# A change to a kernel

A Trainium2 kernel in Tile for eight cores. Each change is traced through the code before it is run; then its result is given, and at the end why.

## The inputs

From the reference program:

~~~python
D_MODEL = 1024
BATCH = 1
SEQ = 512
DEPTH = 2
GRID_W = 64
GLA_HEADS = 4
GLA_DK = 64
GLA_DV = 128
GLA_RANK = 16
GLA_TAU = 16.0
GLA_CHUNK = 64
NA_HEADS = 8
NA_DH = 64
WIN_H = 8
WIN_W = 16
Q_BLOCK_W = 16
K_BLOCK_W = 32
N_EXPERTS = 32
N_GROUPS = 4
EXPERTS_PER_GROUP = N_EXPERTS // N_GROUPS
TOP_K = 2
D_EXPERT = 512
MOE_BLOCK = 128
GLA_QK_W = GLA_HEADS * GLA_DK
GLA_V_W = GLA_HEADS * GLA_DV
NA_W = NA_HEADS * NA_DH
MIX_W = GLA_V_W + NA_W
IN_W = 2 * GLA_QK_W + 2 * GLA_V_W + 2 * GLA_RANK + 3 * NA_W
EPS = 1e-6
NEG = -1e30
kernel_name = "hybrid_gla_natten_grouped_moe_encoder"
_drawn_inputs = setup_float32
def setup_float32(seed: int = 0) -> dict:
    key = jax.random.key(0)
    ks = jax.random.split(key, 20)
    nrm = lambda k, s: jax.random.normal(k, s, jnp.float32)
    D = D_MODEL
    return {
        "x": nrm(ks[0], (BATCH, SEQ, D)),
        "c": nrm(ks[1], (BATCH, D)),
        "w_ada": nrm(ks[2], (DEPTH, D, 6 * D)) * (0.5 * D ** -0.5),
        "b_ada": nrm(ks[3], (DEPTH, 6 * D)) * 0.02,
        "attn_norm": 1.0 + 0.05 * nrm(ks[4], (DEPTH, D)),
        "ffn_norm": 1.0 + 0.05 * nrm(ks[5], (DEPTH, D)),
        "w_in": nrm(ks[6], (DEPTH, D, IN_W)) * D ** -0.5,
        "gla_gate_w": nrm(ks[7], (DEPTH, 2, GLA_RANK, GLA_QK_W)) * GLA_RANK ** -0.5,
        "gla_gate_b": 0.1 * nrm(ks[8], (DEPTH, 2, GLA_QK_W)),
        "gla_out_norm": 1.0 + 0.05 * nrm(ks[9], (DEPTH, GLA_DV)),
        "na_q_norm": 1.0 + 0.05 * nrm(ks[10], (DEPTH, NA_DH)),
        "na_k_norm": 1.0 + 0.05 * nrm(ks[11], (DEPTH, NA_DH)),
        "na_rpb": 0.02 * nrm(ks[12], (DEPTH, NA_HEADS, 2 * WIN_H - 1, 2 * WIN_W - 1)),
        "w_out": nrm(ks[13], (DEPTH, MIX_W, D)) * MIX_W ** -0.5,
        "router_w": nrm(ks[14], (D, N_EXPERTS)) * D ** -0.5,
        "router_b": 0.01 * nrm(ks[15], (N_EXPERTS,)),
        "w1": nrm(ks[16], (DEPTH, N_EXPERTS, D, D_EXPERT)) * D ** -0.5,
        "w3": nrm(ks[17], (DEPTH, N_EXPERTS, D, D_EXPERT)) * D ** -0.5,
        "w2": nrm(ks[18], (DEPTH, N_EXPERTS, D_EXPERT, D)) * D_EXPERT ** -0.5,
    }
def setup_float32(seed=0):
    import zlib
    import numpy as np
    out = dict(_drawn_inputs(seed))
    spreads = {}
    factors = {'na_q_norm': 8.0, 'na_k_norm': 4.388, 'na_rpb': 8.0}
    for name, (base, spread) in spreads.items():
        noise = np.random.default_rng([zlib.crc32(name.encode()), seed]).standard_normal(out[name].shape)
        drawn = base * np.exp(spread * noise) if base else spread * noise
        out[name] = __import__('jax').numpy.asarray(drawn.astype(out[name].dtype))
    for name, factor in factors.items():
        out[name] = (out[name] * factor).astype(out[name].dtype)
    return out
def setup_inputs():
    return {k: jnp.asarray(v).astype(jnp.bfloat16) for k, v in setup_float32(0).items()}
~~~

## The kernel

This version passes the check below. Parts that the changes do not touch are left out, as marked.

~~~python
import numpy as np
import ml_dtypes
import concourse.bass as bass
from concourse import mybir
F32 = mybir.dt.float32
BF = mybir.dt.bfloat16
U16 = mybir.dt.uint16
FP = mybir.dt.float16
ACTF = mybir.ActivationFunctionType
ALU = mybir.AluOpType
AX = mybir.AxisListType
RG = [list(range(8))]
C = 64
I32 = mybir.dt.int32
EPS = 1e-6
NEG = -1e30
BLK = [0, 8, 24, 32]
def input_shard_spec():
    eight = ("core_a", "core_b", "hbm")
    return {
        "gla_gate_w": (None, None, None, ("core_a", "core_b")),
        "gla_gate_b": (None, None, ("core_a", "core_b")),
        "na_rpb": (None, eight, None, None),
        "w1": (None, eight, None, None),
        "w3": (None, eight, None, None),
        "w2": (None, eight, None, None),
    }
def _consts():
    t = np.arange(128)
    a, b = t[:, None], t[None, :]
    cols = {}
    cols["ident"] = (a == b)
    cols["anti"] = (a + b == 127)
    cols["trif"] = ((a <= b).astype(np.float32) - (a <= 63)) / 16
    cols["trib"] = ((a >= b).astype(np.float32) - (a >= 64)) / 16
    cols["ef"] = (a > b) / 16
    cols["eb"] = (a < b) / 16
    cols["scf"] = np.stack([np.ones(128), t <= 63], 1) / 16
    cols["scb"] = np.stack([np.ones(128), t >= 64], 1) / 16
    same = (a // 64) == (b // 64)
    cols["bd64"] = same / 64
    cols["bones"] = same
    cols["btri"] = same & (a < b)
    cols["ones"] = np.ones((128, 128))
    cols["mkb"] = a > b
    cols["iota"] = np.broadcast_to(np.arange(1, 2 * C + 1)[None], (128, 2 * C))
    cols["thr"] = np.broadcast_to(64 * np.arange(7)[None], (128, 7))
    cols["i04"] = np.broadcast_to(np.arange(4)[None], (128, 4))
    m = np.zeros((128, 3, 8, 32), np.float32)
    for ty, n in enumerate([0, 1, 3]):
        q = 16 * n + np.arange(16)
        cs = np.clip(q - 8, 0, 48)
        kc = BLK[n] + np.arange(32)
        ok = (kc[None] >= cs[:, None]) & (kc[None] < cs[:, None] + 16)
        mm = np.where(ok, 0.0, NEG)
        for p in range(128):
            m[127 - p, ty] = mm[8 * (p // 64) + p % 8][None]
    cols_nam = m.reshape(128, 768)
    off, arrs, o = {}, [], 0
    for k, v in cols.items():
        v = np.asarray(v, np.float32)
        off[k] = (o, o + v.shape[1])
        o += v.shape[1]
        arrs.append(v)
    nam = np.asarray(cols_nam, np.float32).astype(ml_dtypes.bfloat16)
    return np.concatenate(arrs, 1).astype(ml_dtypes.bfloat16), off, nam
DUMP = None
def kernel(tc, ins, outs):
    nc = tc.nc
    pid = nc.sync.partition_id()
    pe, act, dve, pool, sp = nc.tensor, nc.scalar, nc.vector, nc.gpsimd, nc.sync
    from contextlib import ExitStack
    st = ExitStack()
    with st:
        EN = mybir.EngineType
# ... lines 76 to 81 left out
        def T(shape, dt=F32, tag=None, bufs=None, name=None):
            return sb.tile(list(shape), dt, tag=tag or name, name=name or tag, bufs=bufs)
        def PS(name="b", dt=F32):
            return ps.tile([128, 512 if dt == F32 else 1024], dt, tag="b", name=name)
        def dump(nm, ap):
            if DUMP is not None and nm in DUMP:
                dd = nc.dram_tensor("d_" + nm, list(ap.shape), ap.dtype)
                sp.dma_start(out=dd[tuple(slice(None) for _ in ap.shape)], in_=ap)
        def mm(out, lhsT, rhs, start, stop, **kw):
            return pe.matmul(out, lhsT, rhs, start=start, stop=stop, skip_group_check=True, **kw)
        wmz = T([128, 128], BF, name="wmz")
        dve.memset(wmz[:], 0.0)
        wps = pw.tile([128, 512], F32, name="wps")
        def warm(n):
            for _ in range(n):
                mm(wps[:].rearrange("p (a c) -> p a c", a=4), wmz[:], wmz[:].unsqueeze(1).to_broadcast([128, 4, 128]), True, True)
        carr, coff, namarr = _consts()
        cdram = nc.inline_tensor(carr, name="kconsts")
        namd = nc.inline_tensor(namarr, name="knam")
        cst = T([128, carr.shape[1]], BF, name="cst")
        bcol = T([128, 96], F32, name="bcol")
        def CC(k):
            return cst[:, coff[k][0]:coff[k][1]]
        ident, ones = CC("ident"), CC("ones")
        def gate(dma, on):
            tc.add_manual_dep(dma.ins, on.ins.name, mybir.DependencyInfo(mybir.DependencyClass.Sync, mybir.DependencyReason.DATA), reason="load order")
        pend, hist, win = [], [], [0]
        def ld(out, in_):
            d = sp.dma_start(out=out, in_=in_)
            while pend:
                gate(d, pend.pop())
            if win[0]:
                if len(hist) >= win[0]:
                    gate(d, hist[-win[0]])
                hist.append(d)
            return d
        def after(inst):
            pend[:] = [inst]
        zt = T([16, 64], BF, name="zt")
        pool.memset(zt[:], 0.0)
        rpb = [nc.dram_tensor(f"rpbpad{l}", [16, 64], BF) for l in range(2)]
        xtok = T([128, 4, 1024], BF, tag="g8", bufs=4, name="xtok")
        def load_wada(l, part):
            n, off = ((256, 0), (512, 2048))[part]
            w = T([128, 8, n], BF, tag=f"wada{part}")
            src = ins["w_ada"][l].rearrange("(p k) c -> p k c", p=128)
            for h in range(2 + 2 * part):
                q = 4 - 2 * part
                ld(w[:, q * h:q * h + q], src[:, q * h:q * h + q, bass.ds(pid * n + off, n)])
            return w
        def load_fm1(l, w):
            src = ins["w_in"][l].rearrange("(k p) c -> p k c", p=128)
            w["fm"] = T([128, 8, 3, 128], BF, tag="wfm")
            ld(w["fm"][:, :, 1, 0:64], src[:, :, bass.ds(pid * 64 + 1568, 64)])
            ld(w["fm"][:, :, 1, 64:128], src[:, :, bass.ds(pid * 64 + 2080, 64)])
        def load_win_a(l, split=False):
            w = {}
            src = ins["w_in"][l].rearrange("(k p) c -> p k c", p=128)
# ... lines 140 to 151 left out
        def load_win_b(l, w, between=lambda: None):
            src = ins["w_in"][l].rearrange("(k p) c -> p k c", p=128)
            hg = (pid // 2) * 64
            if "fm" not in w:
                load_fm1(l, w)
            ld(w["zv"][:, :, 128:192], src[:, :, bass.ds(pid * 64 + 512, 64)])
            ld(w["zv"][:, :, 192:256], src[:, :, bass.ds(hg + 256, 64)])
            between()
            ld(w["fm"][:, :, 0, 0:64], src[:, :, bass.ds(hg, 64)])
            ld(w["fm"][:, :, 2, 0:64], src[:, :, bass.ds(pid * 64 + 1024, 64)])
            ld(w["fm"][:, :, 2, 64:128], src[:, :, bass.ds(pid * 64 + 2592, 64)])
        def dup_win(w):
            pool.tensor_copy(w["fm"][:, :, 0, 64:128], w["zv"][:, :, 192:256])
        def load_wout(l):
            big = T([128, 4, 4, 1024], BF, tag="w2b", name="wout")
            w = big[:, 0:2].rearrange("p a k c -> p (a k) c")
            for h in range(2):
                src = ins["w_out"][l, h * 512:(h + 1) * 512].rearrange("(s p) c -> p s c", p=64)
                for g in range(4):
                    ld(w[h * 64:h * 64 + 64, 2 * g:2 * g + 2], src[:, 2 * g:2 * g + 2])
            return w
        def load_mats(l, ws, *which, hs=(0, 4)):
            for e, i in which:
                nm = ("w1", "w3", "w2")[i]
                n = (8, 8, 4)[i]
                if nm not in ws:
                    ws[nm] = T([128, 4, n, 4096 // n], BF, tag=nm + "b", name=nm)
                src = ins[nm][l, e].rearrange("(k p) c -> p k c", p=128)
                for h in range(*hs):
                    q = n // 4
                    ld(ws[nm][:, e, q * h:q * h + q], src[:, q * h:q * h + q])
        def ldx(t, eng):
            eng.dma_start(out=xtok[:, t], in_=ins["x"][0].rearrange("(t p) f -> p t f", p=128)[:, t])
# ... lines 185 to 201 left out
            def __init__(self, outs_, n):
                self.st = ExitStack()
                self.cc = self.st.enter_context(tc.collective(replica_groups=RG, shared_outs=outs_, sems=n))
                self.i, self.q = 0, []
            def send(self, out, in_, **kw):
                sem = self.cc.sems[self.i]
                self.i += 1
                inc = self.cc.remote_dma_broadcast_einops(out, in_, remote_sem=sem, **kw)
                self.q.append((sem, inc, out))
                return len(self.q) - 1
            def wait(self, j):
                sem, inc, out = self.q[j]
                self.cc.wait_inc(sem, inc, acquire=[out])
            def close(self):
                self.st.close()
        dum = T([1, 8], F32, name="dum")
        def tick():
            return pool.memset(dum[:], 0.0)
# ... lines 220 to 225 left out
        PT = T([128, 3, 512], BF, name="PT")
# ... lines 227 to 236 left out
        def sq_act(t, lo, hi, c):
            junk = T([128, 1024], BF, tag="f2", bufs=8, name="junk")
            act.activation(junk[:, lo:hi], xtok[:, t, lo:hi], ACTF.Square, accum_out=ss4[:, c:c + 1])
        def sq_dve(t, lo, hi, c):
            junk = T([128, 1024], BF, tag="f2", bufs=8, name="junk")
            dve.scalar_tensor_tensor(junk[:, lo:hi], xtok[:, t, lo:hi], 1.0, xtok[:, t, lo:hi], ALU.mult, ALU.mult, accum_out=ss4[:, c:c + 1])
# ... lines 243 to 246 left out
        def xnorm(t):
            return dve.tensor_scalar(xn[:, t], xtok[:, t], rs4[:, t:t + 1], None, ALU.mult)
# ... lines 249 to 254 left out
        def mod_mv(l, w, part, cp=dve.tensor_copy):
            n = (2, 4)[part]
            mp = PS("mp")
            for k in range(8):
                for j in range(n):
                    mm(mp[:, j:j + 1], w[:, k, j * 128:(j + 1) * 128], cact[:, k:k + 1], k == 0 and j == 0, k == 7)
            ms = T([128, n], F32, tag=f"modsend{part}", bufs=2)
            return ms, cp(ms[:], mp[:, 0:n])
        def mod_half(mp, w, k0, k1):
            for k in range(k0, k1):
                for j in range(4):
                    mm(mp[:, j:j + 1], w[:, k, j * 128:(j + 1) * 128], cact[:, k:k + 1], k == 0 and j == 0, k == 7)
        MODP = dict(repeat="R p j -> S p R j")
        def mod_post(l, part, mod):
            n = (2, 4)[part]
            mv = mod[:].rearrange("p r j -> p (r j)")
            o = 48 * l + 16 * part
            dve.tensor_tensor(mv, mv, bcol[:, o:o + 8 * n], ALU.add)
            return mv
        def mod_a(l, mod):
            mv = mod_post(l, 0, mod)
            s1 = T([128, 8], F32, tag="s1", bufs=2)
            dve.scalar_tensor_tensor(s1[:], mv[:, 8:16], 1.0, vcol[:, 8 * l:8 * l + 8], ALU.add, ALU.mult)
            return dict(sh1=mv[:, 0:8], s1=s1)
        def mod_b(l, mod, d):
            mv = mod_post(l, 1, mod)
            d.update(g1=mv[:, 0:8], sh2=mv[:, 8:16], sc2=mv[:, 16:24], g2=mv[:, 24:32])
        def mod_c(l, d):
            s2 = T([128, 8], F32, tag="s2", bufs=2)
            dve.scalar_tensor_tensor(s2[:], d["sc2"], 1.0, vcol[:, 16 + 8 * l:24 + 8 * l], ALU.add, ALU.mult)
            wr = T([128, 8, 32], F32, tag="wr", bufs=1)
            pool.tensor_tensor(wr[:], rw32[:], s2[:].unsqueeze(2).to_broadcast([128, 8, 32]), ALU.mult)
            cp = PS("cp")
            for k in range(8):
                mm(cp[0:64, 0:32], d["sh2"][:, k:k + 1].to_broadcast([128, 64]), rw32[:, k, :], k == 0, k == 7)
            cvec = T([64, 32], F32, tag="cvec", bufs=2)
            dve.tensor_copy(cvec[:], cp[0:64, 0:32])
            d["s2"], d["wr"], d["cvec"] = s2, wr, cvec
        def prep_wz_a(w, mid=lambda: None):
            tp = PS("tp", BF)
            for k in range(8):
                pe.transpose(tp[0:32, k * 128:(k + 1) * 128], w["lf"][:, k, :], ident)
            mid()
            lt = T([32, 8, 128], BF, tag="f2", bufs=8, name="lt")
            act.copy(lt[:], tp[0:32, :].rearrange("p (k c) -> p k c", k=8))
            return lt
        def prep_wz_b(w, lt):
            zps = []
            for h in range(2):
                zp = PS("zp")
                for k in range(4):
                    mm(zp[:, k * 128:(k + 1) * 128], lt[:, 4 * h + k, :], w["gw"][:], True, True)
                zps.append(zp)
            return zps
        def prep_wz_c(w, zps, engs):
            for h in range(2):
                engs[h](w["zv"][:, 4 * h:4 * h + 4, 0:128], zps[h][:].rearrange("p (k c) -> p k c", k=4))
        hpt = [PS("hp", FP) for _ in range(4)]
        hps = [hpt[k // 2][:, (k % 2) * 512:(k % 2) * 512 + 512] for k in range(8)]
        def hp_t(t):
            for k in range(8):
                pe.transpose(hps[k][:, t * 128:t * 128 + 128], xn[:, t, k * 128:(k + 1) * 128], idh[:])
        sq_act(2, 0, 1024, 2)
        sq_dve(3, 0, 512, 3)
        act.activation(ce[:], cT[:], ACTF.Exp, scale=-1.0)
        dve.tensor_scalar(ce[:], ce[:], 1.0, None, ALU.add)
        dve.reciprocal(ce[:], ce[:])
# ... lines 322 to 325 left out
        xnorm(2)
        i_g = xnorm(3)
        hp_t(0)
        hp_t(1)
# ... lines 330 to 337 left out
        lt0 = prep_wz_a(win0)
        hp_t(2)
        hp_t(3)
        zps0 = prep_wz_b(win0, lt0)
        mod0 = mod_a(0, mda)
        after(ia)
        nam = T([128, 768], BF, tag="f2", bufs=8, name="nam")
        vrow2 = T([22, 128], BF, tag="h1", bufs=10, name="vrow2")
        def f_mid():
            ld(vrow2[16:18, 0:64], ins["na_q_norm"][:, :])
            ld(vrow2[16:18, 64:128], ins["na_k_norm"][:, :])
            ld(cst[:, 128:], cdram[:, 128:])
            ld(nam[:], namd[:, :])
        load_win_b(0, win0, f_mid)
        biasT = []
        for l in range(2):
            bt = T([128, 8, 64], BF, tag="h1", bufs=10, name="biasT")
            for b in range(2):
                base = rpb[l][0:1, 8 * b:8 * b + 1]
                src = bass.AP(base.tensor, base.offset, [[64, 8], [1, 8], [1, 512]])
                pool.dma_start(out=bt[64 * b:64 * b + 64].rearrange("p a c -> p (a c)"), in_=src)
            biasT.append(bt)
        ld(vrow2[0:16], ins["ffn_norm"][:, :].rearrange("l (k p) -> (l k) p", p=128))
        for h in range(2):
            ld(vrow2[18:22, 64 * h:64 * h + 64], ins["gla_out_norm"][:, :].rearrange("l (a d) -> (l a) d", a=2))
        xo_tok = T([64, 1024], BF, tag="f2", bufs=8, name="xo_tok")
        ld(xo_tok[:], ins["x"][0, bass.ds(pid * 64, 64), :])
        rwb = T([128, 8, 32], BF, tag="h1", bufs=10, name="rwb")
        ld(rwb[:], ins["router_w"][:, :].rearrange("(k p) e -> p k e", p=128))
        rbrow = T([1, 32], BF, name="rbrow")
        ld(rbrow[:], ins["router_b"][:].unsqueeze(0))
        wadab = [load_wada(0, 1)]
        win1 = {}
# ... lines 371 to 376 left out
        for k in range(8):
            if k in (0, 1, 7):
                act.activation(hT[:, k, :], hps[k], ACTF.Identity, bias=mod0["sh1"][:, k:k + 1], scale=mod0["s1"][:, k:k + 1])
            else:
                dve.tensor_scalar(hT[:, k, :], hps[k], mod0["s1"][:, k:k + 1], mod0["sh1"][:, k:k + 1], ALU.mult, ALU.add)
        prep_wz_c(win0, zps0, (act.copy, dve.tensor_copy))
# ... lines 383 to 385 left out
        xT0 = T([128, 8, 64], F32, tag="xT", bufs=2)
        for l in range(2):
            b2 = T([128, 3, 256], BF, name=f"biasM{l}")
            for ty in range(3):
                pool.tensor_tensor(b2[:, ty].rearrange("p (b k c) -> p k b c", b=4, k=8),
                                   biasT[l][:, :, [16, 8, 0][ty]:[16, 8, 0][ty] + 32].rearrange("p k (b c) -> p k b c", b=4),
                                   nam[:].rearrange("p (a k b c) -> p a k b c", a=3, k=8, b=4)[:, ty], ALU.add)
            biasT[l] = b2
        pool.tensor_copy(rw32[:], rwb[:])
        md = {}
        def gap0():
            mod_b(0, md[0], mod0)
            xp = PS("xp", BF)
            for k in range(8):
                pe.transpose(xp[:, k * 64:(k + 1) * 64], xo_tok[:, k * 128:(k + 1) * 128], ident[0:64, 0:64])
            act.copy(xT0[:], xp[:, 0:512].rearrange("p (k t) -> p k t", k=8))
            rbp = PS("rbp")
            mm(rbp[0:64, 0:32], ones[0:1, 0:64], rbrow[:], True, True)
            dve.tensor_copy(rbb[:], rbp[0:64, 0:32])
            warm(2)
            mod_c(0, mod0)
            warm(2)
        def gap1():
            warm(2)
            mod_b(1, md[1], mod1)
            mod_c(1, mod1)
            warm(4)
        def mixer(l, hT, w, bt, gap, hook, hook2):
            def fm(i, mid_=lambda: None, mid2=lambda: None):
                o = PS("fm")
                for k in ((0, 2, 1, 3, 4, 5, 7, 6) if l == 0 and i == 1 else range(8)):
                    rhs = hT[:, k, :]
                    if i >= 1:
                        rhs = rhs.rearrange("p (r b c) -> p b r c", r=8, b=8)
                    if k == 4:
                        mid_()
                    if k == 6 and i == 2:
                        mid2()
                    mm(o[:], w["fm"][:, k, i, :], rhs, k == 0, k == (6 if l == 0 and i == 1 else 7))
                return o
# ... lines 426 to 437 left out
            def zvt(t):
                o = zv[t // 2][:, (t % 2) * 256:(t % 2) * 256 + 256]
                for k in range(8):
                    mm(o, hT[:, k, t * 128:(t + 1) * 128], w["zv"][:, k, :], k == 0, False)
                mm(o[:, 0:128], ones[0:1, 0:128], w["gb"][:], False, True)
# ... lines 443 to 461 left out
            P = T([128, 4, 256], FP, tag="f2", bufs=8, name="Pna")
# ... lines 463 to 472 left out
            def pmax(h):
                dve.tensor_reduce(nmax[:, 2 * h:2 * h + 2], nas[h][:].rearrange("p (j k) -> p j k", j=2), AX.X, ALU.max, negate=True)
            def pexp(h):
                for j in range(2):
                    n = 2 * h + j
                    act.activation(P[:, n], nas[h][:, j * 256:(j + 1) * 256], ACTF.Exp, bias=nmax[:, n:n + 1], accum_out=nsum[:, n:n + 1])
            def pnorm(h):
                dve.reciprocal(nsum[:, 2 * h:2 * h + 2], nsum[:, 2 * h:2 * h + 2])
                for n in (2 * h, 2 * h + 1):
                    dve.tensor_scalar(P[:, n], P[:, n], nsum[:, n:n + 1], None, ALU.mult)
# ... lines 483 to 527 left out
            def ups():
                for c in range(4):
                    mm(upv[0:64, c, :], kh[:, c, 0, :], vk[:, c, 0, :], True, True)
                    mm(upv[64:128, 3 - c, :], kh[:, c, 1, :], vk[:, c, 0, :], True, True)
            ptp = PS("ptp", FP)
            def ptps():
                for i in range(8):
                    pe.transpose(ptp[:, i * 128:(i + 1) * 128], P[:, i // 2, 128 * (i % 2):128 * (i % 2) + 128], idh[:])
            ggp = fm(2, ups, ptps)
            U = T([128, 3, 64], F32, tag="U")
# ... lines 538 to 566 left out
            PT = T([128, 8, 128], FP, tag="f2", bufs=8, name="PTna")
# ... lines 568 to 589 left out
            i_s = act.copy(send[0:64, :, 0:64], og[0:64, :].rearrange("p (r t) -> p r t", r=8))
            ex.send(recv[:], send[:], rearrange="R p S f -> S p R f")
            hook2(tick())
            ex.wait(0)
# ... lines 594 to 596 left out
            gap()
            return recv
        def attn_out(l, recv, xT, mod, wout):
            rv = recv[0:64].rearrange("p (h a) f -> p h a f", a=2)
            sqr = T([64, 4, 2, 64], BF, tag="h1", bufs=10, name="sqr")
            act.activation(sqr[:, :, 0], rv[:, :, 0, 0:64], ACTF.Square)
# ... lines 603 to 607 left out
            for a in range(2):
                mm(sp4[0:64, 0:256], ones[0:64, 0:64], sqr[:, :, a, :], a == 0, a == 1)
            warm(4)
            s4 = T([64, 4, 64], F32, tag="h1", bufs=10, name="s4")
            rsqrt(nc, act, s4[:], sp4[0:64, 0:256].rearrange("p (h t) -> p h t", h=4), 1.0 / 128, 64 * EPS)
            for h in range(2):
                dve.tensor_tensor(rv[:, 2 * h:2 * h + 2, :, 0:64], rv[:, 2 * h:2 * h + 2, :, 64:128], s4[:, 2 * h:2 * h + 2].unsqueeze(2).to_broadcast([64, 2, 2, 64]), ALU.mult)
            x1 = T([128, 8, 64], F32, tag="xT", bufs=2)
            sq = T([128, 8, 64], BF, tag="h1", bufs=10, name="sqo")
            for h in range(2):
                if h == 0:
                    b0 = PS("wo")
                    bk = [b0[:, 64 * m:64 * m + 64] for m in range(4)]
                else:
                    b0, b1 = PS("wo"), PS("wo")
                    bk = [b0[:, 0:64], b0[:, 64:128], b1[:, 0:64], b1[:, 64:128]]
                for s, m in [(s, m) for s in range(4) for m in range(4)] + [(s, m) for p in (0, 2) for s in range(4, 8) for m in (p, p + 1)]:
                    mm(bk[m], wout[:, s, (4 * h + m) * 128:(4 * h + m + 1) * 128], recv[:, s, 0:64], s == 0 and (m == 0 or h == 1 and m == 2), s == 7)
                for m in range(4):
                    k = 4 * h + m
                    dve.scalar_tensor_tensor(x1[:, k], bk[m], mod["g1"][:, k:k + 1], xT[:, k], ALU.mult, ALU.add)
                    if m % 2:
                        act.activation(sq[:, k - 1:k + 1], x1[:, k - 1:k + 1], ACTF.Square)
            return x1, sq
        def ssum(sq, tok):
            p = PS("ssq")
            for k in range(8):
                mm(p[:, 0:64], ones, sq[:, k, :], k == 0, k == 7)
            if tok:
                for k in range(8):
                    mm(p[0:64, 64:65], sq[:, k, :], ones[:, 0:1], k == 0, k == 7)
            r = T([128, 65], F32, tag="rsd")
            n = 65 if tok else 64
            if tok:
                act.activation(r[:, 0:64], p[:, 0:64], ACTF.Ln, scale=1.0 / 1024, bias=EPS)
                act.activation(r[0:64, 64:65], p[0:64, 64:65], ACTF.Ln, scale=1.0 / 1024, bias=EPS)
                act.activation(r[0:64, 64:65], r[0:64, 64:65], ACTF.Exp, scale=-0.5)
                act.activation(r[:, 0:64], r[:, 0:64], ACTF.Exp, scale=-0.5)
            else:
                rsqrt(nc, act, r[:, 0:64], p[:, 0:64], 1.0 / 1024, EPS)
            return r
        def moe(l, x1, sq1, mod, ws, last, hook, mida, midb, mide, late, lasth):
            lp = PS("lp")
            r = None
            Gr = T([128, 8, 4], BF, tag="Gr")
            h2a = T([128, 8, 512], FP, tag="g8", bufs=4, name="h2all")
            ex = Exch([Gr[:], h2a[:]], 3)
            p, p2 = PS("ssq"), PS("ssq2")
            for h in range(2):
                for k in range(4 * h, 4 * h + 4):
                    mm(lp[0:64, 0:32], x1[:, k, :], mod["wr"][:, k, :], k == 0, k == 7)
                for k in range(4 * h, 4 * h + 4):
                    mm(p2[0:64, 0:1], sq1[:, k, :], ones[:, 0:1], k == 0, k == 7)
                for k in range(4 * h, 4 * h + 4):
                    mm(p[:, 0:64], ones, sq1[:, k, :], k == 0, k == 7)
            warm(5)
            r = T([128, 65], F32, tag="rsd")
            act.activation(r[0:64, 64:65], p2[0:64, 0:1], ACTF.Ln, scale=1.0 / 1024, bias=EPS)
            act.activation(r[0:64, 64:65], r[0:64, 64:65], ACTF.Exp, scale=-0.5)
            act.activation(r[:, 0:64], p[:, 0:64], ACTF.Ln, scale=1.0 / 1024, bias=EPS)
            act.activation(r[:, 0:64], r[:, 0:64], ACTF.Exp, scale=-0.5)
            rb = lambda a, b: r[:, 0:64].unsqueeze(1).to_broadcast([128, b - a, 64])
            h2 = T([128, 8, 64], FP, tag="h1", bufs=10, name="h2own")
            for a in (0, 4):
                pool.tensor_tensor(h2[:, a:a + 4], x1[:, a:a + 4], rb(a, a + 4), ALU.mult)
            lg = T([64, 32], F32, tag="lg")
            dve.scalar_tensor_tensor(lg[:], lp[0:64, 0:32], r[0:64, 64:65], mod["cvec"][:], ALU.mult, ALU.add)
            act.activation(lg[:], lg[:], ACTF.Exp, scale=-1.0)
            g4 = lambda ap: ap.rearrange("p (g e) -> p g e", g=4)
            dve.tensor_scalar(lg[:], lg[:], 1.0, None, ALU.add)
            dve.reciprocal(lg[:], lg[:])
            sel = T([64, 4, 8], F32, tag="sel")
            dve.tensor_tensor(sel[:], g4(lg[:]), g4(rbb[:]), ALU.add)
            m8 = T([64, 4, 8], F32, tag="m8")
            for g in range(4):
                dve.max(m8[:, g], sel[:, g])
            gs = T([64, 4], F32, tag="gs")
            gm = T([64, 1], F32, tag="gm")
            dve.tensor_tensor(gs[:], m8[:, :, 0], m8[:, :, 1], ALU.add)
            dve.tensor_reduce(gm[:], gs[:], AX.X, ALU.max)
            dve.tensor_scalar(gs[:], gs[:], gm[:], 1e30, ALU.is_lt, ALU.mult)
            dve.tensor_tensor(gs[:], gs[:], m8[:, :, 1], ALU.add)
            mk = T([64, 4, 8], F32, tag="mk")
            dve.tensor_tensor(mk[:], sel[:], gs[:].unsqueeze(2).to_broadcast([64, 4, 8]), ALU.is_ge)
            gsum = T([64, 1], F32, tag="gsum")
            dve.scalar_tensor_tensor(mk[:], mk[:], 1.0, g4(lg[:]), ALU.mult, ALU.mult, accum_out=gsum[:])
            dve.reciprocal(gsum[:], gsum[:])
            G = T([128, 32], BF, tag="G")
            for h in range(2):
                i_g = dve.tensor_scalar(G[64 * h:64 * h + 64], mk[:].rearrange("p g e -> p (g e)"), gsum[:], None, ALU.mult)
            dump(f"G{l}", G[:])
            tp = PS("tkp", FP)
            for k in range(8):
                h, j = k // 4, k % 4
                pe.transpose(tp[64 * h:64 * h + 64, j * 128:(j + 1) * 128], h2[:, k, :], idh[:])
            ht = T([128, 512], FP, tag="h1", bufs=10, name="htok")
            act.copy(ht[:], tp[:, 0:512])
            ex.send(Gr[:], G[:], rearrange="R p (S e) -> S p R e")
            ex.send(h2a[:, :, 0:256], ht[:, 0:256], repeat="R p f -> S p R f")
            ex.send(h2a[:, :, 256:512], ht[:, 256:512], repeat="R p f -> S p R f")
            i_g = tick()
            ex.wait(0)
            ex.wait(1)
            ex.wait(2)
            ex.close()
            mida()
            msk = T([128, 32], BF, tag="msk")
            hook(i_g)
            dve.tensor_scalar(msk[:], Gr[:].rearrange("p r e -> p (r e)"), 0.0, None, ALU.is_gt)
            rk = PS("rk")
            mm(rk[:, 0:32], CC("btri"), msk[:], True, False)
            for d in range(1, 8):
                mm(rk[:, 4 * d:32], CC("bones"), msk[:, 0:32 - 4 * d], False, d == 7)
            for R in range(8):
                mm(rk[:, 64:68], CC("bones"), msk[:, 4 * R:4 * R + 4], False, R == 7)
            r1 = T([128, 32, 2], FP, tag="r1")
            dve.scalar_tensor_tensor(r1[:], rk[:, 0:32].unsqueeze(2).to_broadcast([128, 32, 2]), 1.0,
                                     msk[:].unsqueeze(2).to_broadcast([128, 32, 2]), ALU.add, ALU.mult)
            P = T([128, 8, 4, C], BF, tag="g8", bufs=4, name="P")
            iov = CC("iota").rearrange("p (c b) -> p c b", b=2).unsqueeze(1)
            def onehot(q):
                pq = P[:, 2 * q:2 * q + 2].rearrange("p r e (c b) -> p (r e) c b", b=2)
                dve.tensor_tensor(pq, iov[:, :, 0:C // 2].to_broadcast([128, 8, C // 2, 2]),
                                  r1[:, 8 * q:8 * q + 8, :].unsqueeze(2).to_broadcast([128, 8, C // 2, 2]), ALU.is_equal)
            onehot(0)
            cnt = T([128, 4], F32, tag="cnt")
            cmx = T([128, 1], F32, tag="cmx")
            hot = T([128, 4], F32, tag="hot")
            hix = T([128, 2], F32, tag="hix")
            hii = T([128, 2], I32, tag="hii")
            ovr = T([128, 4], F32, tag="ovr")
            r4 = T([128, 8, 2], BF, tag="r4")
            r4e = T([128, 8, 2, 4], BF, tag="r4e")
            g4 = T([64, 8], BF, tag="g4")
            g4e = T([64, 8, 4], BF, tag="g4e")
            hbc = hot[:].unsqueeze(1)
            dve.scalar_tensor_tensor(cnt[:], CC("i04"), 0.125, rk[:, 64:68], ALU.mult, ALU.add)
            onehot(1)
            dve.tensor_reduce(cmx[:], cnt[:], AX.X, ALU.max)
            onehot(2)
            dve.tensor_scalar(hot[:], cnt[:], cmx[:], None, ALU.is_ge)
            onehot(3)
            dve.tensor_tensor(r4e[:], r1[:].rearrange("p (r e) b -> p r b e", e=4), hbc.unsqueeze(1).to_broadcast([128, 8, 2, 4]), ALU.mult)
            dve.tensor_reduce(r4[:], r4e[:], AX.X, ALU.add)
            P4 = T([128, 8, C], BF, tag="h1", bufs=10, name="P4")
            dve.tensor_tensor(P4[:].rearrange("p r (c b) -> p r c b", b=2), iov[:, :, C // 2:C].to_broadcast([128, 8, C // 2, 2]),
                              r4[:].unsqueeze(2).to_broadcast([128, 8, C // 2, 2]), ALU.is_equal)
            dve.scalar_tensor_tensor(r4e[:, 0, 0, :], hot[:], 1.0, CC("i04"), ALU.mult, ALU.mult, accum_out=hix[:, 0:1])
            dve.scalar_tensor_tensor(ovr[:], hot[:], -float(C), cnt[:], ALU.mult, ALU.add)
            dve.tensor_reduce(hix[:, 1:2], ovr[:], AX.X, ALU.max)
            dve.tensor_copy(hii[:], hix[:])
            midb()
            PG = T([64, 32, C], BF, tag="g8", bufs=4, name="PG")
            PG4 = T([64, 8, C], BF, tag="h1", bufs=10, name="PG4")
            pool.tensor_tensor(PG[:], P[0:64].rearrange("p r e c -> p (r e) c"),
                               Gr[0:64].rearrange("p r e -> p (r e)").unsqueeze(2).to_broadcast([64, 32, C]), ALU.mult)
            pool.tensor_tensor(g4e[:], Gr[0:64], hot[0:64].unsqueeze(1).to_broadcast([64, 8, 4]), ALU.mult)
            def ptrans():
                for ti in range(2):
                    tp = PS("ptt", BF)
                    for R in range(8):
                        pe.transpose(tp[:, R * 64:R * 64 + 64], PG[:, 4 * R + 2 * ti:4 * R + 2 * ti + 2, :].rearrange("p e c -> p (e c)"), ident[0:64, 0:64])
                    (dve.tensor_copy, act.copy)[ti](PT[:, ti], tp[:, 0:512])
            def ptrans4():
                tp = PS("ptt", BF)
                for R in range(8):
                    pe.transpose(tp[0:64, R * 64:R * 64 + 64], PG4[:, R, :], ident[0:64, 0:64])
                act.copy(PT[0:64, 2], tp[0:64, 0:512])
            def ada(eng, out, k, in_):
                s_, b_ = mod["s2"][:, k:k + 1], mod["sh2"][:, k:k + 1]
                if eng is act:
                    act.activation(out[:, k], in_, ACTF.Identity, bias=b_, scale=s_)
                else:
                    dve.tensor_scalar(out[:, k], in_, s_, b_, ALU.mult, ALU.add)
            XT = T([128, 8, 4 * C], FP, tag="g8", bufs=4, name="XT")
            for g in range(2):
                A, B = PS("gA"), PS("gB")
                for i in range(2):
                    j = 2 * g + i
                    for R in range(8):
                        mm(A[:, 256 * i:256 * i + 256], h2a[0:64, R, j * 128:(j + 1) * 128], P[0:64, R].rearrange("p e c -> p (e c)"), R == 0, R == 7)
                        mm(B[:, 256 * i:256 * i + 256], h2a[64:128, R, j * 128:(j + 1) * 128], P[64:128, R].rearrange("p e c -> p (e c)"), R == 0, R == 7)
                for i in range(2):
                    ada(act, XT, 2 * g + i, A[:, 256 * i:256 * i + 256])
                    ada(dve, XT, 2 * g + i + 4, B[:, 256 * i:256 * i + 256])
            dve.tensor_reduce(g4[:], g4e[:], AX.X, ALU.add)
            pool.tensor_tensor(PG4[:], P4[0:64], g4[:].unsqueeze(2).to_broadcast([64, 8, C]), ALU.mult)
            XT4 = T([128, 8, C], FP, tag="h1", bufs=10, name="XT4")
            A, B = PS("gA"), PS("gB")
            for j in range(4):
                for R in range(8):
                    mm(A[:, C * j:C * j + C], h2a[0:64, R, j * 128:(j + 1) * 128], P4[0:64, R], R == 0, R == 7)
                    mm(B[:, C * j:C * j + C], h2a[64:128, R, j * 128:(j + 1) * 128], P4[64:128, R], R == 0, R == 7)
            for j in range(4):
                ada(act, XT4, j, A[:, C * j:C * j + C])
                ada(dve, XT4, j + 4, B[:, C * j:C * j + C])
            def silu(h1, h3, n, p, sg=None, hm=None):
                if sg is None:
                    sg = T([128, 512], F32, tag="f2", bufs=8, name="sg")
                    hm = T([128, 512], BF, tag="h1", bufs=10, name="hm")
                sv = sg[0:p, 0:n]
                act.activation(sv, h1, ACTF.Exp, scale=-1.0)
                act.activation(sv, sv, ACTF.Ln, bias=1.0)
                act.activation(sv, sv, ACTF.Exp, scale=-1.0)
                dve.tensor_tensor(sv, sv, h1, ALU.mult)
                dve.tensor_tensor(hm[0:p, 0:n], sv, h3, ALU.mult)
                return hm
            def extra_passes(OV, w1, w3, w2):
                b1, b2 = PS("xa"), PS("xb")
# ... lines 817 to 824 left out
                X = T([64, 1024], FP, tag="f2", bufs=8, name="X")
# ... lines 826 to 849 left out
                    dve.scalar_tensor_tensor(itr[:, 0:4], oh[:], 1.0, CC("i04"), ALU.mult, ALU.mult, accum_out=rmx[:, 1:2])
# ... lines 851 to 891 left out
            def g1(e):
                h1, h3 = PS("h1"), PS("h3")
                for w, h in ((w1, h1), (w3, h3)):
                    for m in range(4):
                        for k in range(8):
                            mm(h[:, m * C:(m + 1) * C], w[:, e, k, m * 128:(m + 1) * 128], XT[:, k, e * C:(e + 1) * C], k == 0, k == 7)
                hms[e] = silu(h1[:, 0:4 * C], h3[:, 0:4 * C], 4 * C, 128)
            def g1x():
                h1, h3 = PS("h1"), PS("h3")
                for w, h in ((w1, h1), (w3, h3)):
                    for k in range(8):
                        mm(h[0:64, :], XT4[:, k, :], w[:, bass.ds(hv, 1), k, :].rearrange("p a c -> p (a c)"), k == 0, k == 7)
                        mm(h[64:128, :], XT[:, k, 3 * C:4 * C], w[:, 3, k, :], k == 0, k == 7)
                return silu(h1[:], h3[:], 512, 128)
            def trx(hm4):
                tp = PS("hmt", BF)
                for m in range(4):
                    pe.transpose(tp[:, 128 * m:128 * m + 128], hm4[:, m * 128:(m + 1) * 128], ident)
                hT4 = T([128, 4, 2 * C], BF, tag="h1", bufs=10, name="hT4")
                dve.tensor_copy(hT4[:], tp[:, 0:512].rearrange("p (m c) -> p m c", m=4))
                return hT4
            def g2(p, hT4=None):
                hsl = lambda i, m: hT4[:, m, C:2 * C] if 2 * p + i == 3 else hms[2 * p + i][:, m * C:(m + 1) * C]
                yps = [PS("yp"), PS("yp")]
                for m in range(4):
                    for nh in range(2):
                        for i in range(2):
                            mm(yps[nh][64 * i:64 * i + 64, :], hsl(i, m), w2[:, 2 * p + i, m, nh * 512:(nh + 1) * 512], m == 0, m == 3)
                for nh, yp in enumerate(yps):
                    (act.copy if nh == 0 else dve.tensor_copy)(y[:, p, nh * 512:(nh + 1) * 512], yp[:])
            def g2x(hT4):
                for nh in range(2):
                    yp = PS("yp")
                    for m in range(4):
                        mm(yp[0:64, :], hT4[:, m, 0:C], w2[:, bass.ds(hv, 1), m, nh * 512:(nh + 1) * 512].rearrange("p a c -> p (a c)"), m == 0, m == 3)
                    (act.copy if nh == 0 else dve.tensor_copy)(y4[0:64, nh * 512:(nh + 1) * 512], yp[0:64, :])
# ... lines 928 to 930 left out
            OV = T([128, 8, 512], BF, tag="g8", bufs=4, name="OV")
# ... lines 932 to 936 left out
            YR = YRt[:, 0].rearrange("p a c -> p (a c)")
# ... lines 938 to 955 left out
            def comb(k, es):
                if k not in cbs:
                    cbs[k] = PS("cb")
                for e in es:
                    if e < 2:
                        mm(cbs[k][:], y[:, e, k * 128:(k + 1) * 128], PT[:, e, :], e == 0, False)
                    else:
                        mm(cbs[k][:], y4[:, k * 128:(k + 1) * 128], PT[:, 2, :], False, True)
# ... lines 964 to 968 left out
            PCS = ((0, 2), (2, 4), (4, 6), (6, 8)) if last else ((0, 4), (4, 6), (6, 8))
            YV = lambda t, a, b, nm: t[:, a * 512:b * 512].rearrange(f"p ({nm} f) -> p {nm} f", **{nm: 8})
# ... lines 971 to 987 left out
            def ysum(a, b):
                hs = slice(a, b)
                yp = PS("ysum")
                n = (b - a) * 64
                for R in range(8):
                    mm(yp[:, 0:n], ident, YR[:, a * 512 + R * n:a * 512 + R * n + n], R == 0, R == 7)
                dve.tensor_tensor(x2[:, hs], yp[:, 0:n].rearrange("p (m t) -> p m t", t=64), x1[:, hs], ALU.add)
# ... lines 995 to 1002 left out
                def emit(i):
                    a, b = PCS[i]
                    tp = PS("xop", BF)
                    for k in range(2):
                        pe.transpose(tp[0:64, k * 128:(k + 1) * 128], x2[:, a + k, :], ident)
                    xo = T([64, 512], BF, tag="h1", bufs=10, name="xo")
                    act.copy(xo[:, 0:256], tp[0:64, 0:256])
                    if i >= 2:
                        ex.wait(ids[i - 2])
                    ids.append(ex.send(fin[i], xo[:, 0:256], repeat="R p f -> S p R f"))
# ... lines 1013 to 1024 left out
        def hk0(i_):
            pass
        def hk1(i_):
            after(i_)
            load_mats(0, moe0, (0, 1), hs=(2, 4))
            load_mats(0, moe0, (1, 0), (1, 1), (2, 0))
        def hk2(i_):
            after(i_)
            load_mats(0, moe0, (2, 1), (3, 0), (3, 1), (0, 2), (1, 2), (2, 2), (3, 2))
            st1["wada"] = load_wada(1, 0)
            win1.update(load_win_a(1))
            load_win_b(1, win1)
        def mida0():
            warm(9)
        def midb0():
            warm(2)
        def mide0():
            pass
        def late1():
            md["msa"], _ = mod_mv(1, st1["wada"], 0)
        def lasth0():
            after(tick())
            wadab.append(load_wada(1, 1))
        mod1 = {}
        moe1 = {}
        recv = mixer(0, hT, win0, biasT[0], gap0, hk0, hk1)
        x1, sq1 = attn_out(0, recv, xT0, mod0, wout0)
# ... lines 1052 to 1076 left out
        def hk4(i_):
            after(i_)
            load_mats(1, moe1, (1, 1), (2, 0), (2, 1))
        def hk5(i_):
            after(i_)
            load_mats(1, moe1, (3, 0), (3, 1), (0, 2), (1, 2), (2, 2), (3, 2))
        recv = mixer(1, hT1, win1, biasT[1], gap1, hk0, hk4)
        x3, sq3 = attn_out(1, recv, x2, mod1, st1["wout"])
        dump("x3", x3[:])
        moe(1, x3, sq3, mod1, moe1, True, hk5, lambda: warm(9), lambda: warm(2), lambda: None, lambda: None, lambda: None)
def rsqrt(nc, act, out, in_, scale, eps):
    act.activation(out, in_, ACTF.Ln, scale=scale, bias=eps)
    act.activation(out, out, ACTF.Exp, scale=-0.5)
~~~

## The check

Each version is built for the chip and then run in the instruction-level simulator with its race detector on. The run must end, and the outputs must be finite and agree with the reference within bounds. A version can fail by a data race, a semaphore race, a deadlock, NaN or inf, wrong values, a read of memory that it has not written, or a refusal by the build. The simulator fills memory that was never written with NaN and refuses most reads of bytes that still belong to an earlier tile. Tile gives a tile its slot at its first write; tiles of one tag take their slots in the order in which the code first writes them, while other ready work may be reordered; a deadlock over slots is found when the kernel is built. The race detector takes semaphore waits and drains, with what follows from them, as order. Queue order serves between TensorE's matmuls and transposes, except in the row-tile case below; on another engine it does not order a compute instruction's write after an earlier compute instruction's read, whatever the distance. It also counts as data races, when nothing orders them, two engines on one PSUM bank and 32-partition quadrant, reads included; two matmuls from different row tiles of one tiling mode into one bank and quadrant; and two Pool instructions in which different Q7 cores both read or both write the same 16 partitions, the cores being counted from each operand's start partition. A wait on an engine's compute instruction covers its earlier compute instructions. Most reads of SBUF or PSUM bytes last written under another tensor's name are refused, padding included.

## Change 1, to the kernel above

~~~diff
--- before.py
+++ after.py
@@ -38,15 +38,12 @@
     cols["scf"] = np.stack([np.ones(128), t <= 63], 1) / 16
     cols["scb"] = np.stack([np.ones(128), t >= 64], 1) / 16
     same = (a // 64) == (b // 64)
-    cols["bd64"] = same / 64
-    cols["bones"] = same
     cols["btri"] = same & (a < b)
-    cols["ones"] = np.ones((128, 128))
     cols["mkb"] = a > b
     cols["iota"] = np.broadcast_to(np.arange(1, 2 * C + 1)[None], (128, 2 * C))
     cols["thr"] = np.broadcast_to(64 * np.arange(7)[None], (128, 7))
     cols["i04"] = np.broadcast_to(np.arange(4)[None], (128, 4))
-    m = np.zeros((128, 3, 8, 32), np.float32)
+    m = np.zeros((128, 3, 32), np.float32)
     for ty, n in enumerate([0, 1, 3]):
         q = 16 * n + np.arange(16)
         cs = np.clip(q - 8, 0, 48)
@@ -54,8 +51,8 @@
         ok = (kc[None] >= cs[:, None]) & (kc[None] < cs[:, None] + 16)
         mm = np.where(ok, 0.0, NEG)
         for p in range(128):
-            m[127 - p, ty] = mm[8 * (p // 64) + p % 8][None]
-    cols_nam = m.reshape(128, 768)
+            m[127 - p, ty] = mm[8 * (p // 64) + p % 8]
+    cols_nam = m.reshape(128, 96)
     off, arrs, o = {}, [], 0
     for k, v in cols.items():
         v = np.asarray(v, np.float32)
@@ -100,7 +97,19 @@
         namd = nc.inline_tensor(namarr, name="knam")
         cst = T([128, carr.shape[1]], BF, name="cst")
         bcol = T([128, 96], F32, name="bcol")
+        built = {}
+        for nm, v in (("ones", 1.0), ("bones", 1.0), ("bd64", 1.0 / 64)):
+            b_ = T([128, 128], BF, name="c" + nm)
+            if nm == "ones":
+                pool.memset(b_[:], v)
+            else:
+                pool.memset(b_[:], 0.0)
+                for h in range(2):
+                    pool.memset(b_[64 * h:64 * h + 64, 64 * h:64 * h + 64], v)
+            built[nm] = b_[:]
         def CC(k):
+            if k in built:
+                return built[k]
             return cst[:, coff[k][0]:coff[k][1]]
         ident, ones = CC("ident"), CC("ones")
         def gate(dma, on):
@@ -341,7 +350,7 @@
         zps0 = prep_wz_b(win0, lt0)
         mod0 = mod_a(0, mda)
         after(ia)
-        nam = T([128, 768], BF, tag="f2", bufs=8, name="nam")
+        nam = T([128, 96], BF, tag="f2", bufs=8, name="nam")
         vrow2 = T([22, 128], BF, tag="h1", bufs=10, name="vrow2")
         def f_mid():
             ld(vrow2[16:18, 0:64], ins["na_q_norm"][:, :])
@@ -389,7 +398,7 @@
             for ty in range(3):
                 pool.tensor_tensor(b2[:, ty].rearrange("p (b k c) -> p k b c", b=4, k=8),
                                    biasT[l][:, :, [16, 8, 0][ty]:[16, 8, 0][ty] + 32].rearrange("p k (b c) -> p k b c", b=4),
-                                   nam[:].rearrange("p (a k b c) -> p a k b c", a=3, k=8, b=4)[:, ty], ALU.add)
+                                   nam[:].rearrange("p (a b c) -> p a b c", a=3, b=4)[:, ty].unsqueeze(1).to_broadcast([128, 8, 4, 8]), ALU.add)
             biasT[l] = b2
         pool.tensor_copy(rw32[:], rwb[:])
         md = {}
@@ -615,14 +624,13 @@
             x1 = T([128, 8, 64], F32, tag="xT", bufs=2)
             sq = T([128, 8, 64], BF, tag="h1", bufs=10, name="sqo")
             for h in range(2):
-                if h == 0:
-                    b0 = PS("wo")
-                    bk = [b0[:, 64 * m:64 * m + 64] for m in range(4)]
-                else:
-                    b0, b1 = PS("wo"), PS("wo")
-                    bk = [b0[:, 0:64], b0[:, 64:128], b1[:, 0:64], b1[:, 64:128]]
-                for s, m in [(s, m) for s in range(4) for m in range(4)] + [(s, m) for p in (0, 2) for s in range(4, 8) for m in (p, p + 1)]:
-                    mm(bk[m], wout[:, s, (4 * h + m) * 128:(4 * h + m + 1) * 128], recv[:, s, 0:64], s == 0 and (m == 0 or h == 1 and m == 2), s == 7)
+                b0, b1 = PS("wo"), PS("wo")
+                bk = [b0[:, 0:64], b0[:, 64:128], b1[:, 0:64], b1[:, 64:128]]
+                for g in range(2):
+                    for p in (0, 2):
+                        for s in range(4 * g, 4 * g + 4):
+                            for m in (p, p + 1):
+                                mm(bk[m], wout[:, s, (4 * h + m) * 128:(4 * h + m + 1) * 128], recv[:, s, 0:64], s == 0 and m == p, s == 7)
                 for m in range(4):
                     k = 4 * h + m
                     dve.scalar_tensor_tensor(x1[:, k], bk[m], mod["g1"][:, k:k + 1], xT[:, k], ALU.mult, ALU.add)
@@ -654,8 +662,9 @@
             ex = Exch([Gr[:], h2a[:]], 3)
             p, p2 = PS("ssq"), PS("ssq2")
             for h in range(2):
-                for k in range(4 * h, 4 * h + 4):
-                    mm(lp[0:64, 0:32], x1[:, k, :], mod["wr"][:, k, :], k == 0, k == 7)
+                for q in (4 * h, 4 * h + 2):
+                    for k in (q, q + 1):
+                        mm(lp[0:64, 0:32], x1[:, k, :], mod["wr"][:, k, :], k == 0, k == 7)
                 for k in range(4 * h, 4 * h + 4):
                     mm(p2[0:64, 0:1], sq1[:, k, :], ones[:, 0:1], k == 0, k == 7)
                 for k in range(4 * h, 4 * h + 4):
@@ -683,18 +692,18 @@
                 dve.max(m8[:, g], sel[:, g])
             gs = T([64, 4], F32, tag="gs")
             gm = T([64, 1], F32, tag="gm")
+            mk = T([64, 4, 8], F32, tag="mk")
+            gsum = T([64, 1], F32, tag="gsum")
             dve.tensor_tensor(gs[:], m8[:, :, 0], m8[:, :, 1], ALU.add)
+            dve.tensor_tensor(mk[:], sel[:], m8[:, :, 1:2].to_broadcast([64, 4, 8]), ALU.is_ge)
             dve.tensor_reduce(gm[:], gs[:], AX.X, ALU.max)
-            dve.tensor_scalar(gs[:], gs[:], gm[:], 1e30, ALU.is_lt, ALU.mult)
-            dve.tensor_tensor(gs[:], gs[:], m8[:, :, 1], ALU.add)
-            mk = T([64, 4, 8], F32, tag="mk")
-            dve.tensor_tensor(mk[:], sel[:], gs[:].unsqueeze(2).to_broadcast([64, 4, 8]), ALU.is_ge)
-            gsum = T([64, 1], F32, tag="gsum")
-            dve.scalar_tensor_tensor(mk[:], mk[:], 1.0, g4(lg[:]), ALU.mult, ALU.mult, accum_out=gsum[:])
+            dve.tensor_tensor(mk[:], mk[:], g4(lg[:]), ALU.mult)
+            dve.scalar_tensor_tensor(mk[:], gs[:].unsqueeze(2).to_broadcast([64, 4, 8]), gm[:], mk[:], ALU.is_ge, ALU.mult, accum_out=gsum[:])
             dve.reciprocal(gsum[:], gsum[:])
             G = T([128, 32], BF, tag="G")
-            for h in range(2):
-                i_g = dve.tensor_scalar(G[64 * h:64 * h + 64], mk[:].rearrange("p g e -> p (g e)"), gsum[:], None, ALU.mult)
+            mkv = mk[:].rearrange("p g e -> p (g e)")
+            act.activation(G[64:128], mkv, ACTF.Copy, scale=gsum[:])
+            dve.tensor_scalar(G[0:64], mkv, gsum[:], None, ALU.mult)
             dump(f"G{l}", G[:])
             tp = PS("tkp", FP)
             for k in range(8):
@@ -718,8 +727,9 @@
             mm(rk[:, 0:32], CC("btri"), msk[:], True, False)
             for d in range(1, 8):
                 mm(rk[:, 4 * d:32], CC("bones"), msk[:, 0:32 - 4 * d], False, d == 7)
+            rc = PS("rc")
             for R in range(8):
-                mm(rk[:, 64:68], CC("bones"), msk[:, 4 * R:4 * R + 4], False, R == 7)
+                mm(rc[:, 0:4], CC("bones"), msk[:, 4 * R:4 * R + 4], False, R == 7)
             r1 = T([128, 32, 2], FP, tag="r1")
             dve.scalar_tensor_tensor(r1[:], rk[:, 0:32].unsqueeze(2).to_broadcast([128, 32, 2]), 1.0,
                                      msk[:].unsqueeze(2).to_broadcast([128, 32, 2]), ALU.add, ALU.mult)
@@ -741,12 +751,12 @@
             g4 = T([64, 8], BF, tag="g4")
             g4e = T([64, 8, 4], BF, tag="g4e")
             hbc = hot[:].unsqueeze(1)
-            dve.scalar_tensor_tensor(cnt[:], CC("i04"), 0.125, rk[:, 64:68], ALU.mult, ALU.add)
             onehot(1)
+            dve.scalar_tensor_tensor(cnt[:], CC("i04"), 0.125, rc[:, 0:4], ALU.mult, ALU.add)
+            onehot(2)
             dve.tensor_reduce(cmx[:], cnt[:], AX.X, ALU.max)
-            onehot(2)
+            onehot(3)
             dve.tensor_scalar(hot[:], cnt[:], cmx[:], None, ALU.is_ge)
-            onehot(3)
             dve.tensor_tensor(r4e[:], r1[:].rearrange("p (r e) b -> p r b e", e=4), hbc.unsqueeze(1).to_broadcast([128, 8, 2, 4]), ALU.mult)
             dve.tensor_reduce(r4[:], r4e[:], AX.X, ALU.add)
             P4 = T([128, 8, C], BF, tag="h1", bufs=10, name="P4")
@@ -782,11 +792,11 @@
             XT = T([128, 8, 4 * C], FP, tag="g8", bufs=4, name="XT")
             for g in range(2):
                 A, B = PS("gA"), PS("gB")
-                for i in range(2):
-                    j = 2 * g + i
-                    for R in range(8):
-                        mm(A[:, 256 * i:256 * i + 256], h2a[0:64, R, j * 128:(j + 1) * 128], P[0:64, R].rearrange("p e c -> p (e c)"), R == 0, R == 7)
-                        mm(B[:, 256 * i:256 * i + 256], h2a[64:128, R, j * 128:(j + 1) * 128], P[64:128, R].rearrange("p e c -> p (e c)"), R == 0, R == 7)
+                for R in range(8):
+                    for i in range(2):
+                        j = 2 * g + i
+                        for bk, h in ((A, slice(0, 64)), (B, slice(64, 128))):
+                            mm(bk[:, 256 * i:256 * i + 256], h2a[h, R, j * 128:(j + 1) * 128], P[h, R].rearrange("p e c -> p (e c)"), R == 0 and i == 0, R == 7)
                 for i in range(2):
                     ada(act, XT, 2 * g + i, A[:, 256 * i:256 * i + 256])
                     ada(dve, XT, 2 * g + i + 4, B[:, 256 * i:256 * i + 256])
~~~

### Trace

1. The hunks in order.
   - `_consts`: drops `bd64`, `bones` and `ones` from the table. The mask becomes `(128, 3, 32)`, flattened to 96 columns.
   - `built`: three bf16 [128,128] tiles, `cones`, `cbones` and `cbd64`, filled by Pool memsets. `CC` looks there first.
   - `nam`: 96 columns under tag `f2`. The bias add broadcasts it over k.
   - `attn_out`: both halves use two `wo` tiles, with a new s/m order and start flag.
   - `moe`, `lp` loop: split into pairs of k.
   - Selection: `mk`, `gs` and `gsum` are computed another way. `G[64:128]` moves to ScalarE.
   - Counts: they move from `rk[:, 64:68]` to a new PSUM tile `rc`, columns 0:4.
   - One-hot calls reordered, and `cnt` reads `rc`.
   - XT gather: R becomes the outer loop, with start `R == 0 and i == 0`.

2. Constants. The removed table columns are 3 × 128 × 2 = 768 bytes per partition, and the new tiles are 3 × 256 = 768 bytes, so space is neutral. `ident` stays first in the dictionary, so `cst[:, 128:]` still starts after it, and `coff` is recomputed. The value 1/64 is exact in bf16. `bones` is zero plus two 64×64 diagonal blocks of 1, which equals `same`; `bd64` likewise. All three are written before any reader in the code, and under their own names.

3. Pool memsets. Does `b_[64:128, 64:128]` clash with its neighbours? The full memset before it writes partitions 64–127 with cores 4–7. The block starts at partition 64, so by the check's counting cores 0–3 write them. Those two share bytes, so Tile has a write-after-write dependency to order. The next full memset, of `cbd64`, touches the same partitions but other bytes, and no printed line makes a data dependency there. The check as printed counts both-write pairs by the same 16 partitions and names no overlapping bytes; whether something orders this pair is not settled by the printed text. This stays open as a possible race, not a certain one.

4. Mask. Old layout: per ty, 8 copies of 32 columns. New: `nam` viewed as (a=3, b=4, c=8), ty picked, giving [128,4,8], then unsqueezed to [128,8,4,8] with step 0 on k. The output is `p k b c` = [128,8,4,8] and in0 has the same shape. Every k reads `mm[row][8b+c]`, the old value. SBUF operands only, so Pool may read them.

5. `attn_out`. For h=0: `b0` holds m=0,1 and `b1` holds m=2,3. First trip g=0, p=0, s=0: m=0 starts and clears b0's bank; m=1 has start False, finds clear bits in columns 64:128 and overwrites. At p=2, s=0: m=2 starts on b1, and m=3 overwrites. Middle trip s=4 (g=1): all accumulate. Last: s=7, m=3 with stop. Each m receives s=0..7 once. The h=1 pass is the same. One more `wo` tile is requested for h=0; its readers are the `x1` operations immediately after, so no slot cycle shows. Some lines of `attn_out` before this are left out, but they do not enter these flags.

6. `lp` loop. For h=0 the k order is 0,1 then 2,3; for h=1 it is 4,5 then 6,7. Identical instruction order, start at k=0, stop at k=7.

7. Selection. Old: the threshold in a losing group was raised by 1e30. New: `mk = (sel >= second)`, times `lg`, then `(gs >= gm) * mk` with a sum into `gsum`. For the winning group `gs >= gm` is 1, for the others 0. Result: `lg` at the two chosen experts and 0 elsewhere, as before. `m8[:, :, 1:2]` is [64,4,1] and broadcasts to [64,4,8]. `gs` is no longer overwritten before this read. In-place `mk` has equal patterns in and out.

8. `G`. ScalarE reads `mkv` and `gsum` on partitions 0–63 and writes 64–127; VectorE writes 0–63. The regions are disjoint, in SBUF. The old VectorE form made the same partition shift. ScalarE takes a [P,1] scale operand. `i_g` is no longer set here, but `i_g = tick()` assigns it before `hook(i_g)`.

9. Counts. Old lines: `mm(rk[:, 0:32], CC("btri"), msk[:], True, False)` opened the bank, and the counts went to `rk[:, 64:68]` of that bank. That start cleared all 512 columns' bits, so the R=0 matmul on 64:68 overwrote although its start flag was False. New lines: `rc = PS("rc")` and `mm(rc[:, 0:4], CC("bones"), msk[:, 4 * R:4 * R + 4], False, R == 7)`.
   - R=0: start False. R=3: False. R=7: False, stop True. No matmul on `rc` ever has start True.
   - `rk`'s start cannot help: `PS` hands out [128,512] fp32, 2 KiB, one whole bank, and `rk` is still live (read by the `r1` operation), so `rc` is in another bank. The Trainium skill's PSUM page says a start clears only the bank it writes.
   - No memset of `rc` is printed, and an engine write would not change the bits anyway. `skip_group_check=True` in `mm` means no group check is asked for.

10. Are the bits in `rc`'s bank perhaps clear? First writes before `rc` in the first `moe`, going back: `rk`, `tkp`, `ssq`, `ssq2`, `lp`, then the `wo` tiles of h=1. The number of slots of tag `b` is in left-out lines. With seven or six slots in rotation the old occupant is an h=1 `wo` tile, whose matmuls wrote columns 0:64 on 128 partitions and so set the bits of columns 0:4. With five it is `lp`, columns 0:32, partitions 0:64. Only the bank of `tkp`, whose fp16 transposes leave bits clear, would turn R=0 into an overwrite; being recent, it is an unlikely pick. The same situation returns in the second `moe`.

11. What follows. With the bit set, R=0 adds onto the old tile's fp32 word, so the accumulate takes as input bytes that still belong to an earlier tile. The simulator follows the written-bits and refuses a read of such bytes. If it did not count the accumulate as a read, `rc` would be stale attention projection plus the counts, and `cnt`, `cmx`, `hot` and `hix` would differ by partition: `P4` and the extra expert slot would be wrong, a wrong-values failure later.

12. One-hot reorder. `cnt` now follows `onehot(1)`, `cmx` follows `onehot(2)`, and `hot` follows `onehot(3)`. Each still precedes its reader, and `r4e` comes after `hot`. `rc` is the only PSUM tensor input of the `cnt` operation. This closes apart from the contents of `rc`.

13. XT gather. g=0, R=0, i=0: A starts and B starts. i=1: start False, bits of columns 256:512 clear, overwrite. R=4: all accumulate. R=7: stop. The row tiles 0:64 and 64:128 keep separate banks A and B. Closed by `R == 0 and i == 0`.

14. Weighing. The `rc` group without a start is fixed in the code and met in the first `moe`; it depends only on which old tile held the bank, and nearly all candidates leave the bits set. The Pool core overlap comes earlier but rests on whether something orders the pair. The forecast is that the first accumulate into `rc` consumes another tile's bytes and is refused, with wrong values as the nearest alternative.

Verdict before the run: it reads memory that it has not written, or goes out of bounds (chance of passing: 5 in 100).

### Result

The version read memory that it had not written, or went out of bounds.

~~~text
concourse.bass_interp.WorkerFailure: Worker process crashed during simulation: 1 (exit code 1), 2 (exit code 1), 7 (exit code 1), 8 (exit code 1)
Worker 1 raised RuntimeError: Attempt to read data for psum tensor rc_956 (id: 44) accessed memory that's potentially conflicting with
- wo_760 (line 82, id: 37)
(The other workers' errors are in this exception's `raised`, and on stderr.)
~~~

## Trying a fix

Steps 9 to 11 of the trace found this fault. The message has `rc_956` read while its bytes still belong to `wo_760`, the old tile that step 10 expected: no matmul on `rc` has start True, so R=0 accumulates. One repair is to start the group at R=0.

~~~diff
--- before.py
+++ after.py
@@ -730,5 +730,5 @@
             rc = PS("rc")
             for R in range(8):
-                mm(rc[:, 0:4], CC("bones"), msk[:, 4 * R:4 * R + 4], False, R == 7)
+                mm(rc[:, 0:4], CC("bones"), msk[:, 4 * R:4 * R + 4], R == 0, R == 7)
             r1 = T([128, 32, 2], FP, tag="r1")
             dve.scalar_tensor_tensor(r1[:], rk[:, 0:32].unsqueeze(2).to_broadcast([128, 32, 2]), 1.0,
~~~

With `R == 0` as start, the first matmul clears the bits of the bank of `rc` and overwrites columns 0:4; the other seven add. `rk` lies in another bank, so its sums stay. The space total does not change. What remains is what the stop hid, the code that runs after the first matmul on `rc`; the Pool memsets of step 3, whose full and block writes use different cores but are ordered by their shared bytes, ran before it, and a deadlock over slots of tag `b` with `rc` and one more `wo` would have been found when the kernel was built. A pass is likely. Chance of passing: 83 in 100.

The patched version passed the check.

The run confirms that a start at R=0 removes the refusal; the patched version was not run on a chip. The patch cures the fault, adds no order and gives up neither an overlap nor a part of the change. The forecast's "ordered by their shared bytes" holds within `cbones` or `cbd64`, but not between the last block memset of `cbones` and the full memset of `cbd64`, which share no bytes. No run tested the other hunks alone.

## Why change 1 failed

The old counts needed no start of their own: `mm(rk[:, 0:32], CC("btri"), msk[:], True, False)` had cleared the written-bits of their bank. The deciding rule is the Trainium skill's PSUM page: a start clears only its own bank × quadrants, and a matmul without it adds where the bit is set. The refusal is the checker's. A chip would, by that page, add old projections to the counts with no error (not run).

The trace in hindsight. The forecast was right, and by the true cause. Step 9 decided it. The verdict does not hang on it, but step 10 understates the h=1 `wo` matmuls, which write columns 0:128 of their tile and not just 0:64.

Step 10 rested on the left-out slot count of tag `b`; the message settles that guess for a `wo` tile, which fits six or seven slots. Step 11's open alternative, that the accumulate might not count as a read, is settled: it is refused. Step 3's possible race in the Pool memsets is not reported, since the patched version keeps them unchanged and passes; whether that is because their bytes differ or because something orders them is not shown.

To carry over. When a matmul accumulation group is moved out of a PSUM bank that another group's start had cleared into a tile of its own, check that its first matmul now carries start, or that the kernel writes zeros over its output first, so that adding and overwriting give the same sums.
